# A change to a kernel

A Trainium2 kernel in raw Bass. Each change is traced through the code before it is run; then its result is given, and at the end why.

## The inputs

From the reference program:

~~~python
D_MODEL = 1024
BATCH = 1
SEQ = 512
DEPTH = 2
PLE_DIM = 256
EPS = 1e-6
A_GROUPS = 8
A_WIDTH = D_MODEL
CONV_WIDTH = 3
B_GROUPS = 8
B_WIDTH = D_MODEL
B_GDIM = B_WIDTH // B_GROUPS
B_CHUNK = 128
EVEN_IN = 4 * A_WIDTH + 3 * B_WIDTH
EVEN_MIX = A_WIDTH + B_WIDTH
EVEN_SPLITS = [A_WIDTH, 2 * A_WIDTH, 3 * A_WIDTH, 4 * A_WIDTH,
               4 * A_WIDTH + B_WIDTH, 4 * A_WIDTH + 2 * B_WIDTH]
C_HEADS = 8
C_DQK = D_MODEL // C_HEADS
C_DV = 2 * D_MODEL // C_HEADS
C_QK = C_HEADS * C_DQK
C_WIDTH = C_HEADS * C_DV
C_CHUNK = 128
ODD_IN = 2 * C_QK + 3 * C_WIDTH + 2 * C_HEADS
ODD_SPLITS = [C_QK, 2 * C_QK, 2 * C_QK + C_WIDTH, 2 * C_QK + 2 * C_WIDTH, 2 * C_QK + 3 * C_WIDTH]
N_EVEN = (DEPTH + 1) // 2
N_ODD = DEPTH // 2
kernel_name = 'hybrid_conv_gmlp_mlstm_trunk'
_drawn_inputs = setup_inputs
def setup_inputs(seed: int = 0) -> dict:
    key = jax.random.key(seed)
    ks = jax.random.split(key, 20)
    def nrm(k, shape, scale):
        return scale * jax.random.normal(k, shape, jnp.float32)
    f_bias = jnp.linspace(3.0, 6.0, C_HEADS, dtype=jnp.float32)
    b_if = jnp.concatenate([nrm(ks[16], (N_ODD, C_HEADS), 0.1),
                            f_bias[None, :] + nrm(ks[17], (N_ODD, C_HEADS), 0.1)], axis=-1)
    return {
        'x': nrm(ks[0], (BATCH, SEQ, D_MODEL), 1.0),
        'p': nrm(ks[1], (DEPTH, BATCH, SEQ, PLE_DIM), 1.0),
        'pre_g': 1.0 + nrm(ks[2], (DEPTH, D_MODEL), 0.02),
        'post_g': 1.0 + nrm(ks[3], (DEPTH, D_MODEL), 0.02),
        'ple_g': 1.0 + nrm(ks[4], (DEPTH, D_MODEL), 0.02),
        'w_ple': nrm(ks[5], (DEPTH, PLE_DIM, D_MODEL), PLE_DIM ** -0.5),
        'w_ple_gate': nrm(ks[6], (DEPTH, D_MODEL, D_MODEL), D_MODEL ** -0.5),
        'even_w_in': nrm(ks[7], (N_EVEN, D_MODEL, EVEN_IN), D_MODEL ** -0.5),
        'even_conv_w': nrm(ks[8], (N_EVEN, CONV_WIDTH, A_WIDTH), CONV_WIDTH ** -0.5),
        'even_ln_g': 1.0 + nrm(ks[9], (N_EVEN, B_WIDTH), 0.02),
        'even_ln_b': nrm(ks[10], (N_EVEN, B_WIDTH), 0.02),
        'even_w_s': nrm(ks[11], (N_EVEN, B_GROUPS, B_CHUNK, B_CHUNK), B_CHUNK ** -0.5),
        'even_b_s': nrm(ks[12], (N_EVEN, B_CHUNK, B_GROUPS), 0.1),
        'even_w_out': nrm(ks[13], (N_EVEN, EVEN_MIX, D_MODEL), EVEN_MIX ** -0.5),
        'odd_w_in': nrm(ks[14], (N_ODD, D_MODEL, ODD_IN), D_MODEL ** -0.5),
        'odd_b_if': b_if,
        'odd_mh_g': 1.0 + nrm(ks[15], (N_ODD, C_HEADS, C_DV), 0.02),
        'odd_w_out': nrm(ks[18], (N_ODD, C_WIDTH, D_MODEL), C_WIDTH ** -0.5),
    }
def setup_inputs(seed=0):
    import zlib
    import numpy as np
    out = dict(_drawn_inputs(seed))
    spreads = {}
    factors = {'ple_g': 28.867, 'even_ln_g': 15.351, 'even_ln_b': 15.567, 'odd_mh_g': 26.342}
    for name, (base, spread) in spreads.items():
        noise = np.random.default_rng([zlib.crc32(name.encode()), seed]).standard_normal(out[name].shape)
        drawn = base * np.exp(spread * noise) if base else spread * noise
        out[name] = __import__('jax').numpy.asarray(drawn.astype(out[name].dtype))
    for name, factor in factors.items():
        out[name] = (out[name] * factor).astype(out[name].dtype)
    return out
~~~

## The kernel

This version passes the check below. Parts that the changes do not touch are left out, as marked.

~~~python
import concourse.bass as bass
from concourse import mybir
F32 = mybir.dt.float32
F32R = mybir.dt.float32r
ACT = mybir.ActivationFunctionType
ALU = mybir.AluOpType
P = 128
SEQ = 512
D = 1024
TILES = SEQ // P
KD = D // P
PLE = 256
WIDE = 2048
HEADS = 8
DV = 256
EPS = 1e-6
SLOT = 2048
NEVER = -1e30
UNITS = 7
ORDER_FIRST = (1, 2, 5, 6, 3, 7, 4)
ORDER = (1, 5, 6, 3, 2, 7, 4)
L_PLACE = {p: k for k, p in enumerate(ORDER)}
RING = 3
ROWS_IN = 4 * UNITS
KIND = "vaaaabb"
STEPS = [(u, p) for u in range(UNITS) for p in (ORDER if u else ORDER_FIRST)]
STEP = {what: g for g, what in enumerate(STEPS)}
LN_AT = {(1, 3): (0,), (1, 4): (1,), (2, 1): (2,), (2, 3): (3,), (3, 1): (4,), (3, 3): (5,), (4, 1): (6,),
# ... lines 29 to 42 stand in the diff
S_OV0 = S_GATE[0] + 4
S_GIF = S_OV0 + 2
S_QK0 = S_GIF + 1
S_PAIR = S_QK0 + 2
S_OUT[1] = S_PAIR + 3 * 8 + 4
S_PLE[1] = S_OUT[1] + 8
S_GATE[1] = S_PLE[1] + 1
SLOTS = S_GATE[1] + 4
N_OUT = [0, 0]
N_PLE = [N_OUT[0] + 8, 0]
N_GATE = [N_PLE[0] + 8, 0]
N_OV0 = N_GATE[0] + 8
N_GIF = N_OV0 + 4
N_QK0 = N_GIF + 1
N_PAIR = N_QK0 + 4
N_OUT[1] = N_PAIR + 3 * 16 + 8
N_PLE[1] = N_OUT[1] + 8
N_GATE[1] = N_PLE[1] + 8
def slot_ends():
    ends, halves = [], 0
    def half():
        nonlocal halves
        halves += 1
        ends.append((HALF, halves))
    def full(n):
        ends.append((PRODUCT, n))
    def tail(l):
        for nb in range(2):
            for _ in range(3):
                half()
            full(N_OUT[l] + 4 * nb + 4)
        full(N_PLE[l] + 8)
        for nb in range(2):
            half()
            full(N_GATE[l] + 4 * nb + 4)
    tail(0)
    half()
    full(N_OV0 + 4)
    full(N_GIF + 1)
    full(N_QK0 + 2)
    full(N_QK0 + 4)
    for j in range(4):
        for k in range(4):
            full(N_PAIR + 16 * j + 2 * k + 2)
        if j < 3:
            half()
            full(N_PAIR + 16 * j + 12)
            full(N_PAIR + 16 * j + 14)
            full(N_PAIR + 16 * j + 16)
    tail(1)
    return ends
HALF, PRODUCT = range(2)
# ... lines 95 to 107 left out
def trunk(nc, x, p_in, slots, g_rows, ln_rows, w_mix, b_mix, conv_w, gate_bias, head_g, out):
# ... lines 109 to 192 left out
    sem = nc.alloc_semaphore
# ... lines 194 to 204 left out
    dve_freed = sem("dve_freed")
    ident_ready = sem("ident_ready")
    const_ready = sem("const_ready")
    pre_sum = sem("pre_sum")
    post_sum = sem("post_sum")
    pool_step = sem("pool_step")
    pre_rstd = sem("pre_rstd")
    post_rstd = sem("post_rstd")
    ln_rstd = sem("ln_rstd")
    head_rstd = sem("head_rstd")
    scaled_ready = sem("scaled_ready")
    xt_ready = sem("xt_ready")
    xhi_ready = sem("xhi_ready")
    xlo_ready = sem("xlo_ready")
    pt_ready = sem("pt_ready")
    phi_ready = sem("phi_ready")
    plo_ready = sem("plo_ready")
    h_ready = sem("h_ready")
    gated_ready = sem("gated_ready")
    silu_in = sem("silu_in")
    ln_stats = sem("ln_stats")
    vst_ready = sem("vst_ready")
    mix_ready = sem("mix_ready")
    wt_ready = sem("wt_ready")
    y_ready = sem("y_ready")
    dve_step = sem("dve_step")
    act_step = sem("act_step")
    gif_ready = sem("gif_ready")
    gif_act = sem("gif_act")
    rows_ready = sem("rows_ready")
    rowst_ready = sem("rowst_ready")
    sc_ready = sem("sc_ready")
    rm_ready = sem("rm_ready")
    scores_ready = sem("scores_ready")
    isc_ready = sem("isc_ready")
    arg_ready = sem("arg_ready")
    exp_ready = sem("exp_ready")
    kw_ready = sem("kw_ready")
    probs_ready = sem("probs_ready")
    dstate_ready = sem("dstate_ready")
    state_ready = sem("state_ready")
    num_ready = sem("num_ready")
    num_used = sem("num_used")
    msq_ready = sem("msq_ready")
    hc_ready = sem("hc_ready")
    yt_ready = sem("yt_ready")
    x_raw_in = sem("x_raw_in")
    v_raw_in = sem("v_raw_in")
    y_raw_in = sem("y_raw_in")
    z_raw_in = sem("z_raw_in")
    ln_in = sem("ln_in")
# ... lines 256 to 264 stand in the diff
    first_sum = sem("first_sum")
    first_rstd = sem("first_rstd")
    first_scaled = sem("first_scaled")
    first_xt = sem("first_xt")
    lhs_hi = {p: sem(f"lhs_hi{p}") for p in (1, 2, 4, 5, 6, 3, 7)}
    lhs_lo = {p: sem(f"lhs_lo{p}") for p in (1, 2, 4, 5, 6, 3, 7)}
    full_ready = {p: sem(f"full{p}_ready") for p in (11, 21, 12, 5, 7, 6, 3)}
    b_copied = sem("b_copied")
    s5_copied = sem("s5_copied")
    c_made = sem("c_made")
    s5_made = sem("s5_made")
    a_free = sem("a_free")
    b_free = sem("b_free")
    c_free = sem("c_free")
    s5_free = sem("s5_free")
    ac_ready = sem("ac_ready")
    tanh_ready = sem("tanh_ready")
    zt_ready = sem("zt_ready")
    gt_ready = sem("gt_ready")
    conv_ready = sem("conv_ready")
    tap_ready = sem("tap_ready")
    scales_ready = sem("scales_ready")
    y32_a = sem("y32_a")
    y32_b = sem("y32_b")
    ln_done = sem("ln_done")
    yb_ready = sem("yb_ready")
    ybt_ready = sem("ybt_ready")
    yhi_ready = sem("yhi_ready")
    warm = sem("warm")
    def wait_slot_used(eng, s, i, per_step):
        kind, value = SLOT_END[s]
        stride = 0
        if per_step:
            kind2, value2 = SLOT_END[s + per_step]
            assert kind2 == kind
            stride = value2 - value
        eng.wait_ge(half_used if kind == HALF else product_ready, stride * i + value)
    block = nc.Block()
    block.__enter__()
    def a_of(tp):
        return bank[tp]
    def b_of(tp):
        return bank[2 + tp]
    def c_of(tp):
        return bank[4 + tp]
    def split_done(u, p):
        return 2 * STEP[u, p] + 2
    def s5_used(u, tp):
        return 2 * (u - 1) + tp + 1
    @block.sync
    def _(sp):
        def load(s, r, wait=True):
            if wait:
                sp.wait_ge(lo_ready, 2 * s - 2)
            sp.dma_start(raw[:, r], slots[s + ROWS_IN] if isinstance(s, int) else
                         slots[bass.ds(s + ROWS_IN, 1)].rearrange("a p n -> (a p) n")).then_inc(raw_in[r], 16)
        def row(dst, src, done):
            sp.dma_start(dst[:, :], src.to_broadcast([P, D])).then_inc(done, 16)
        def block_in(u, row, b, landed):
            sp.dma_start(raw7[:, b], slots[4 * u + row]).then_inc(landed, 16)
        sp.dma_start(h[:, 0], x[0:P, :]).then_inc(x_in[0], 16)
        row(g_first, g_rows[0:1, :], g_in)
        sp.dma_start(h[:, 1], x[P:2 * P, :]).then_inc(x_in[1], 16)
        block_in(0, B11, BX, x_raw_in)
        for t in range(2, TILES):
            sp.dma_start(h[:, t], x[t * P:(t + 1) * P, :]).then_inc(x_in[t], 16)
        block_in(0, B21, BZ, z_raw_in)
        block_in(0, B12, BV, v_raw_in)
        block_in(0, B22, BY, y_raw_in)
        sp.dma_start(wt[:, :, :], w_mix).then_inc(const_in, 16)
        sp.dma_start(b_tok[:, :], b_mix).then_inc(const_in, 16)
        sp.dma_start(conv_sb[:, :, :], conv_w).then_inc(const_in, 16)
        sp.dma_start(head_g_sb[:, :], head_g).then_inc(const_in, 16)
        sp.dma_start(bias_sb[0:8, :], gate_bias[0:8, :]).then_inc(const_in, 16)
        sp.dma_start(bias_sb[32:40, :], gate_bias[8:16, :]).then_inc(const_in, 16)
        sp.wait_ge(first_scaled, TILES)
        sp.wait_ge(warm, 1)
        row(ln_g, ln_rows[0:1, :], ln_in)
# ... lines 343 to 355 stand in the diff
            if u == 0:
                sp.wait_ge(w7_lo_ready, split_done(0, 3))
# ... lines 358 to 364 stand in the diff
                load(0, 0, wait=False)
                load(1, 1, wait=False)
        sp.wait_ge(w7_lo_ready, split_done(UNITS - 1, 4))
        def loads(first, last):
            steps = (last - first) // 2
            with sp.Fori(0, steps) as i:
                for r in range(2):
                    load(2 * i + (first + r), (first + r) % 2)
            for s in range(first + 2 * steps, last):
                load(s, s % 2)
        def tail(l):
            sp.dma_start(p_sb[:, :, :], p_in[l].rearrange("(t q) c -> q t c", q=P)).then_inc(tail_in, 16)
            row(g_post, g_rows[3 * l + 1:3 * l + 2, :], tail_in)
            row(g_ple, g_rows[3 * l + 2:3 * l + 3, :], tail_in)
        tail(0)
        load(2, 0)
        load(3, 1)
        sp.wait_ge(y_ready, 16)
        for t in range(TILES):
            sp.dma_start(h[:, t], x[t * P:(t + 1) * P, :]).then_inc(h_in, 16)
        row(g_pre, g_rows[3:4, :], g_pre_in)
        loads(4, S_OUT[1] + 4)
        sp.wait_ge(y_ready, 32)
        tail(1)
        loads(S_OUT[1] + 4, SLOTS)
        for half in range(2):
            c = slice(half * SEQ, (half + 1) * SEQ)
            for t in range(TILES):
                sp.wait_ge(gated_ready, 8 + (4 * half + t) + 1)
                sp.dma_start(out[t * P:(t + 1) * P, c], h[:, t, c]).then_inc(stored, 16)
        sp.wait_ge(stored, 16 * 2 * TILES)
    @block.gpsimd
    def _(pool):
        steps = [0]
        def link(ins):
            ins.then_inc(pool_step, 1)
            steps[0] += 1
            pool.wait_ge(pool_step, steps[0])
        link(pool.memset(ident[:, :], 0.0))
        pool.affine_select(out=ident[:, :], in_=ident[:, :], compare_op=ALU.not_equal, fill=1.0, base=0,
                           pattern=[[-1, P]], channel_multiplier=1).then_inc(ident_ready, 1)
        pool.memset(minus_half[:, :], -0.5).then_inc(const_ready, 1)
        pool.memset(eps_tile[:, :], EPS).then_inc(const_ready, 1)
        pool.wait_ge(const_ready, 2)
        def rstd_of(ready, count, first, second, dst, done):
            pool.wait_ge(ready, count)
            link(pool.tensor_tensor(dst, first, second, ALU.add))
            link(pool.tensor_scalar(dst, dst, 1.0 / D, EPS, ALU.mult, ALU.add))
            pool.tensor_tensor(dst, dst, minus_half[:, 0:1], ALU.pow).then_inc(done, 1)
        def pre(e):
            count = 2 * e + 2 if e // 4 != 1 else 12 + e - 4 + 1
            rstd_of(pre_sum, count, sums[:, 2 * e:2 * e + 1], sums[:, 2 * e + 1:2 * e + 2],
                    rstds[:, e:e + 1], pre_rstd)
        def post(l, t):
            c = 32 + 8 * l + 2 * t
            rstd_of(post_sum, 8 * l + 4 + t + 1, sums[:, c:c + 1], sums[:, c + 1:c + 2],
                    rstds[:, 16 + 4 * l + t:17 + 4 * l + t], post_rstd)
# ... lines 422 to 439 stand in the diff
                    first_rstd)
        pool.wait_ge(const_in, 16 * 6)
# ... lines 442 to 453 stand in the diff
            post(l, 0)
            post(l, 1)
            pre(e)
            post(l, 2)
            pre(e + 1)
            post(l, 3)
            pre(e + 2)
            pre(e + 3)
        tail_norms(0)
        for t in range(TILES):
            pre(4 + t)
        pool.wait_ge(gated_ready, 8)
        link(pool.memset(mask[:, :], 0.0))
        pool.affine_select(out=mask[:, :], in_=mask[:, :], compare_op=ALU.is_ge, fill=NEVER, base=0,
                           pattern=[[1, P]], channel_multiplier=-1).then_inc(wt_ready, 1)
        fixed_steps = steps[0]
        with pool.Fori(0, HEADS // 2) as j:
            for a in range(2):
                pool.wait_ge(msq_ready, 2 * j + (a + 1))
                pool.tensor_tensor(msq[:, a], msq[:, a], eps_tile[:, 0:4], ALU.add).then_inc(pool_step, 1)
                pool.wait_ge(pool_step, 2 * j + (fixed_steps + a + 1))
                pool.tensor_tensor(msq[:, a], msq[:, a], minus_half[:, 0:4], ALU.pow).then_inc(head_rstd, 1)
        steps[0] += HEADS
        tail_norms(1)
    @block.scalar
    def _(act):
        def hi(s, i=0, per_step=0):
            r = s % 2
            act.wait_ge(raw_in[r], 8 * per_step * i + (8 * s + 16 - 8 * r))
            if isinstance(s, int) and s < 2:
                act.wait_ge(prod_done, 2 * (7 * UNITS - 3 + s) + 2)
            else:
                wait_slot_used(act, s - 2, i, per_step)
            for half in range(2):
                c = slice(half * SLOT // 2, (half + 1) * SLOT // 2)
                act.activation(w_hi[:, r, c], raw[:, r, c], ACT.Copy).then_inc(hi_ready, 1)
        def h_square(e, t, half):
            square_any(h[:, t, half * SEQ:(half + 1) * SEQ], sums[:, 2 * e + half:2 * e + half + 1], pre_sum)
        last = {}
        def square_any(src, dst, done):
            if last:
                act.wait_ge(last["sem"], last["n"])
            act.activation(square[:, 0:SEQ], src, ACT.Square, accum_out=dst).then_inc(done, 1)
            count[id(done)] = count.get(id(done), 0) + 1
            last.update(sem=done, n=count[id(done)])
        count = {}
        def x_high(e, t):
            for q in range(2):
                act.wait_ge(xt_ready, 2 * e + q + 1)
                act.activation(x_hi[:, 4 * q:4 * q + 4, t * P:(t + 1) * P],
                               bank[norm_bank(e, t) + q][:, :].rearrange("p (k c) -> p k c", k=4),
                               ACT.Copy).then_inc(xhi_ready, 1)
        def hi7(g):
            u, p = STEPS[g]
            if p == 1:
                act.wait_ge(x_raw_in, 16 * (u + 1))
            if p == 2:
                act.wait_ge(z_raw_in, 16 * (u + 1))
            if p == 3:
# ... lines 513 to 519 stand in the diff
            for half in range(2):
# ... lines 521 to 528 stand in the diff
            for half in range(2):
                c = 24 + 2 * t + half
                square_any(h[:, t, half * SEQ:(half + 1) * SEQ], sums[:, c:c + 1], first_sum)
        def four(q):
            return q[:, :].rearrange("p (k c) -> p k c", k=4)
        def left(t, q, p, full):
            b = bank[(6 if t % 2 == 0 else 4) + q]
            at = slice((t % 2) * P, (t % 2 + 1) * P)
            act.wait_ge(first_xt, 2 * t + q + 1)
            if p:
                act.activation(l_hi[:, L_PLACE[p], :, at], four(b), ACT.Copy).then_inc(lhs_hi[p], 1)
            if full:
                dst = {11: f11, 12: f12, 21: f21}[full]
                act.activation(dst[:, :, at], four(b), ACT.Copy).then_inc(full_ready[full], 1)
        def left_sum(p, src):
            act.wait_ge(full_ready[p], 2 if p == 5 else 1)
            act.activation(l_hi[:, L_PLACE[p]], src[:, :, :], ACT.Copy).then_inc(lhs_hi[p], 1)
        x_squares(0)
        x_squares(1)
        left(0, 0, 1, 11)
        left(0, 1, 2, 12)
        hi7(0)
        x_squares(2)
        left(1, 0, 1, 11)
        left(1, 1, 2, 12)
        x_squares(3)
        left(2, 0, None, 21)
        left(2, 1, 4, None)
        hi7(1)
        left(3, 0, None, 21)
        left(3, 1, 4, None)
        def b_copy(u, tp):
            act.wait_ge(prod_done, 2 * STEP[u, 1] + tp + 1)
            if u:
                act.wait_ge(b_free, 2 * (u - 1) + tp + 1)
            else:
                act.wait_ge(warm, 1)
            act.activation(b_of(tp)[:, :], a_of(tp)[:, :], ACT.Copy).then_inc(b_copied, 1)
        def s5_copy(u, tp):
            act.wait_ge(prod_done, 2 * STEP[u, 5] + tp + 1)
            if u:
                act.wait_ge(s5_made if u == 1 else s5_free, s5_used(max(u - 1, 1), tp))
            act.activation(s5[:, tp], c_of(tp)[:, :], ACT.Copy).then_inc(s5_copied, 1)
        def v_copy0(src, p, first, tile, tp, done):
            act.wait_ge(prod_done, 2 * STEP[0, p] + tp + 1)
            act.activation(v_even[:, first:first + 4, tile, :], four(src(tp)), ACT.Copy).then_inc(done, 1)
        def ac_copy(u, p, src, tp):
            act.wait_ge(prod_done, 2 * STEP[u, p] + tp + 1)
            if p == 4:
                act.wait_ge(a_free, 2 * u + tp + 1)
            elif u > 1:
                act.wait_ge(b_free, 2 * (u - 1) + tp + 1)
# ... lines 581 to 608 left out
        def y_high(tile):
# ... lines 610 to 613 left out
            if tile < 14:
                act.wait_ge(prod_done, 2 * (7 * (UNITS - 1) + tile // 2) + 2)
            else:
                act.wait_ge(s5_free, s5_used(UNITS - 1, 1))
# ... lines 618 to 637 left out
        for u in range(1, UNITS):
            was, now = KIND[u - 1], KIND[u]
            for k in range(7):
# ... lines 641 to 666 left out
                if u == UNITS - 1 and k >= 3:
                    mixed(k - 3)
                if 7 * u + k + 2 < 7 * UNITS:
# ... lines 670 to 672 left out
                if u == UNITS - 1 and k >= 1:
                    y_high(2 * k - 2)
                    y_high(2 * k - 1)
        for tp in range(2):
            wide_tanh(UNITS - 1, 4, b_of, tp)
# ... lines 678 to 796 left out
        def pair(j, more):
# ... lines 798 to 833 left out
            if more:
# ... lines 835 to 842 left out
        assert S_PAIR % 2 == 0
        act.wait_ge(pre_sum, 16)
        with act.Fori(0, 3) as j:
            pair(j, True)
        pair(3, False)
        act.wait_ge(probs_ready, HEADS)
        tail(1)
    @block.vector
    def _(dve):
        def lo(s, i=0, per_step=0):
            r = s % 2
            if isinstance(s, int) and s < 2:
                dve.wait_ge(prod_done, 2 * (7 * UNITS - 3 + s) + 2)
            else:
                wait_slot_used(dve, s - 2, i, per_step)
            for half in range(2):
                c = slice(half * SLOT // 2, (half + 1) * SLOT // 2)
                dve.wait_ge(hi_ready, 2 * per_step * i + (2 * s + half + 1))
                dve.tensor_tensor(w_lo[:, r, c], raw[:, r, c], w_hi[:, r, c].bitcast(F32),
                                  ALU.subtract).then_inc(lo_ready, 1)
        own = {"n": 0, "i": 0, "stride": 0}
        def step(ins):
            ins.then_inc(dve_step, 1)
            own["n"] += 1
            dve.wait_ge(dve_step, own["i"] * own["stride"] + own["n"])
        def enter(i, stride):
            own.update(i=i, stride=stride, start=own["n"])
        def leave(passes):
            assert own["n"] - own["start"] == own["stride"], own
            own.update(i=0, n=own["start"] + passes * own["stride"], stride=0)
        def normalise(e, t, g):
            dve.wait_ge(pre_rstd, e + 1)
            if e % 4 >= 2:
                dve.wait_ge(xt_ready, 2 * e - 2)
            dve.scalar_tensor_tensor(scaled[:, t % 2], h[:, t], rstds[:, e:e + 1], g[:, :], ALU.mult,
                                     ALU.mult).then_inc(scaled_ready, 1)
        def x_low(e, t):
            for q in range(2):
                dve.wait_ge(xhi_ready, 2 * e + q + 1)
                at = (slice(None), slice(4 * q, 4 * q + 4), slice(t * P, (t + 1) * P))
                dve.tensor_tensor(x_lo[at], bank[norm_bank(e, t) + q][:, :].rearrange("p (k c) -> p k c", k=4),
                                  x_hi[at].bitcast(F32), ALU.subtract).then_inc(xlo_ready, 1)
        def lo7(g):
            if g >= RING:
                dve.wait_ge(prod_done, 2 * (g - RING) + 2)
            for half in range(2):
                c = slice(half * SLOT // 2, (half + 1) * SLOT // 2)
                dve.wait_ge(w7_hi_ready, 2 * g + half + 1)
                dve.tensor_tensor(w7_lo[:, g % RING, c], raw7[:, source(*STEPS[g]), c],
                                  w7_hi[:, g % RING, c].bitcast(F32), ALU.subtract).then_inc(w7_lo_ready, 1)
        def add(u, p, dst, one, two, done):
# ... lines 894 to 907 stand in the diff
            add(0, 5, BA, BX, BV, s5_sum)
        def first_norm(t):
            dve.wait_ge(first_rstd, t + 1)
            if t >= 2:
                dve.wait_ge(first_xt, 2 * t - 2)
            dve.scalar_tensor_tensor(scaled[:, t % 2], h[:, t], rstds[:, 12 + t:13 + t], g_first[:, :], ALU.mult,
                                     ALU.mult).then_inc(first_scaled, 1)
        def four(q):
            return q[:, :].rearrange("p (k c) -> p k c", k=4)
        def left(t, q, p):
            b = bank[(6 if t % 2 == 0 else 4) + q]
            at = slice((t % 2) * P, (t % 2 + 1) * P)
            dve.wait_ge(lhs_hi[p], t % 2 + 1)
            if p in (1, 2):
                dve.wait_ge(full_ready[11 if p == 1 else 12], t + 1)
            dve.tensor_tensor(l_lo[:, L_PLACE[p], :, at], four(b), l_hi[:, L_PLACE[p], :, at].bitcast(F32),
                              ALU.subtract).then_inc(lhs_lo[p], 1)
        def less(t):
            b = bank[(6 if t % 2 == 0 else 4) + 1]
            at = slice((t % 2) * P, (t % 2 + 1) * P)
            dve.wait_ge(full_ready[21], t % 2 + 1)
            dve.wait_ge(first_xt, 2 * t + 2)
            dve.tensor_tensor(f5[:, :, at], f21[:, :, at], four(b), ALU.subtract).then_inc(full_ready[5], 1)
        def left_sum(p, src):
            dve.wait_ge(lhs_hi[p], 1)
            dve.tensor_tensor(l_lo[:, L_PLACE[p]], src[:, :, :], l_hi[:, L_PLACE[p]].bitcast(F32),
                              ALU.subtract).then_inc(lhs_lo[p], 1)
        dve.wait_ge(g_in, 16)
        first_norm(0)
        first_norm(1)
        left(0, 0, 1)
        left(0, 1, 2)
        lo7(0)
        first_norm(2)
        left(1, 0, 1)
        left(1, 1, 2)
        first_norm(3)
        left(2, 1, 4)
        less(2)
        lo7(1)
        left(3, 1, 4)
        less(3)
        def c_make(u, tp):
            dve.wait_ge(s5_copied, 2 * u + tp + 1)
            dve.wait_ge(prod_done, 2 * STEP[u, 6] + tp + 1)
            dve.tensor_tensor(c_of(tp)[:, :], s5[:, tp], b_of(tp)[:, :], ALU.subtract).then_inc(c_made, 1)
        def s5_make(u, tp):
            dve.wait_ge(prod_done, 2 * STEP[u, 7] + tp + 1)
            dve.wait_ge(c_made, 2 * u + tp + 1)
            if KIND[u] == "v":
                dve.tensor_tensor(v_even[:, 4:8, 2 + tp, :], s5[:, tp].rearrange("p (g c) -> p g c", g=4),
# ... lines 959 to 965 left out
        def ln_apply(n):
# ... lines 967 to 973 left out
            dve.scalar_tensor_tensor(v, v, rstds[:, 32 + t:33 + t], b, ALU.mult, ALU.add).then_inc(ln_done, 1)
# ... lines 975 to 979 left out
        def g_make(u, src, tp, t, done):
            dve.wait_ge(tanh_ready, 4 * (u - 1) + t + 1)
            if u > 1:
                dve.wait_ge(gt_ready, 2 * (u - 1))
            step(dve.scalar_tensor_tensor(th_a[:, t], th_a[:, t], 1.0, src[:, 0:2 * P], ALU.add, ALU.mult))
            dve.tensor_tensor(g_tok[:, t], th_a[:, t], src[:, 2 * P:4 * P], ALU.mult).then_inc(done, 1)
        def conv(n):
            f = n % 2
            dve.wait_ge(conv_ready, n + 1)
            dst = y32[:, n]
            for tap in (1, 0):
                step(dve.scalar_tensor_tensor(dst, conv_in[:, f, tap:tap + SEQ], conv_sb[:, tap, n:n + 1], dst,
                                              ALU.mult, ALU.add))
            dve.wait_ge(gt_ready, n + 1)
            dve.tensor_tensor(dst, dst, bank[7][:, :], ALU.mult).then_inc(y32_a, 1)
        def wide_silu(u, src, tp, t, done):
            dve.wait_ge(tanh_ready, 4 * (u - 1) + t + 1)
            dve.scalar_tensor_tensor(th_b[:, tp], th_b[:, tp], 1.0, src(tp)[:, :], ALU.add,
                                     ALU.mult).then_inc(done, 1)
        def gu_make(u, src, tp, t, ready, done):
            dve.wait_ge(ready, 2 * u + tp + 1)
            dve.tensor_tensor(gu[:, t], th_b[:, tp], src, ALU.mult).then_inc(done, 1)
        def mix_make(g):
            dve.wait_ge(mix_ready, g + 1)
            if g >= 2:
                dve.wait_ge(ybt_ready, g - 1)
            if g % 4 == 0:
                u = UNITS - 2 + g // 4
                dve.wait_ge(c_free, 2 * u + 2)
                dve.wait_ge(s5_free, s5_used(u, 1))
            dve.scalar_tensor_tensor(yb[:, g % 2].rearrange("p (n c) -> p n c", n=TILES), four(bank[6]),
                                     b_tok[:, g:g + 1], gu[:, :, (g % 4) * P:(g % 4 + 1) * P], ALU.add,
                                     ALU.mult).then_inc(yb_ready, 1)
        def y_low(tile):
            dve.wait_ge(yhi_ready, tile + 1)
            dve.tensor_tensor(y0_tiles(tile, 1)[1], y32[:, tile:tile + 1],
                              y0_tiles(tile, 1)[0].bitcast(F32), ALU.subtract).then_inc(y_ready, 1)
        for k in range(7):
            if k == 0:
                s5_add()
                left_sum(5, f5)
                dve.wait_ge(full_ready[11], 2)
                dve.wait_ge(full_ready[5], 2)
                dve.tensor_tensor(f21[:, :, :], f11[:, :, :], f21[:, :, :], ALU.subtract).then_inc(full_ready[7], 1)
                dve.wait_ge(full_ready[7], 1)
                dve.tensor_tensor(f11[:, :, :], f5[:, :, :], f11[:, :, :], ALU.subtract).then_inc(full_ready[6], 1)
                dve.wait_ge(full_ready[6], 1)
                dve.wait_ge(full_ready[12], 2)
                dve.tensor_tensor(f12[:, :, :], f11[:, :, :], f12[:, :, :], ALU.add).then_inc(full_ready[3], 1)
                left_sum(6, f11)
                left_sum(3, f12)
            if k == 4:
                c_make(0, 1)
            if k == 6:
# ... lines 1034 to 1040 stand in the diff
                dve.tensor_scalar(conv_sb[:, :, :], conv_sb[:, :, :], 0.5, None, ALU.mult).then_inc(scales_ready, 1)
                dve.wait_ge(scales_ready, 1)
                step(dve.tensor_scalar(head_g_sb[:, :], head_g_sb[:, :], 0.25, None, ALU.mult))
                dve.wait_ge(first_xt, 2 * TILES)
                step(dve.memset(conv_in[:, :, 0:2], 0.0))
            if k == 3:
                c_make(0, 0)
            if k == 4:
                for tp in range(2):
                    stats(0, tp, a_free, tp + 1)
# ... lines 1051 to 1057 stand in the diff
            was, now = KIND[u - 1], KIND[u]
            for k in range(7):
                g = 7 * u + k
                if k == 3:
                    c_make(u, 1)
                if k == 6:
                    s5_make(u, 1)
                if was == "a" and k == 0:
                    for tp in range(2):
                        z_make(u - 1, b_of, tp, 2 + tp, b_free)
                if g + 2 < 7 * UNITS:
                    lo7(g + 2)
                else:
                    lo(k - 5)
                if k == 0:
                    for tp in range(2):
                        if was == "v":
                            stats(0, 2 + tp, b_free, tp + 1)
                            stats(1, 2 + tp, s5_made, tp + 1)
                        elif was == "a":
                            g_make(u - 1, s5[:, tp], tp, 2 + tp, s5_free)
                        else:
                            wide_silu(u - 1, b_of, tp, 2 + tp, b_free)
                            gu_make(u - 1, s5[:, tp], tp, 2 + tp, b_free, s5_free)
                    if was == "v":
                        dve.wait_ge(dve_step, own["n"])
                        for t in range(TILES):
                            dve.bn_aggr(bn_mv[:, t], bn_out[:, t]).then_inc(ln_stats, 1)
                if k == 2:
                    c_make(u, 0)
                if k == 4 and now == "a":
                    for tp in range(2):
                        g_make(u, c_of(tp), tp, tp, c_free)
                if was == "a" and k in (2, 4):
                    conv(2 * (u - 2) + (k - 2) // 2)
                for n in LN_AT.get((u, k), ()):
                    ln_apply(n)
                if u == UNITS - 1 and 2 <= k <= 5:
                    mix_make(k - 2)
                if k == 5:
                    for tp in range(2):
                        if now == "a":
                            z_make(u, a_of, tp, tp, a_free)
                        else:
# ... lines 1102 to 1109 stand in the diff
                if u == UNITS - 1 and k >= 1:
                    y_low(2 * k - 2)
                    y_low(2 * k - 1)
        for tp in range(2):
            wide_silu(UNITS - 1, b_of, tp, 2 + tp, b_free)
            gu_make(UNITS - 1, s5[:, tp], tp, 2 + tp, b_free, s5_free)
        def split_y(f, tile, src):
            at = bass.ds(tile, 1)
            step(dve.tensor_scalar(y_hi[:, at, :].rearrange("p a t -> p (a t)"), src, 1.0, None, ALU.mult))
            dve.tensor_tensor(y_lo[:, at, :].rearrange("p a t -> p (a t)"), src,
                              y_hi[:, at, :].rearrange("p a t -> p (a t)").bitcast(F32),
                              ALU.subtract).then_inc(y_ready, 1)
        def tail(l):
            s = S_OUT[l]
            for q in range(4):
                if l == 0 and q == 0:
                    mix_make(4)
                lo(s + q + 2)
                if l == 0 and q == 0:
                    mix_make(5)
                    y_low(12)
                    mix_make(6)
                    y_low(13)
                    mix_make(7)
                    y_low(14)
                    y_low(15)
                if l == 1:
                    odd_tail(q)
            for q in range(2):
                dve.wait_ge(phi_ready, 2 * l + q + 1)
                dve.tensor_tensor(p_lo[:, q, :], bank[6 + q][:, :], p_hi[:, q, :].bitcast(F32),
                                  ALU.subtract).then_inc(plo_ready, 1)
            for q in range(4, 7):
                lo(s + q + 2)
            dve.wait_ge(tail_in, 48 * (l + 1))
            if l == 0:
                dve.wait_ge(h_in, 16 * TILES)
            def residual(t):
                dve.wait_ge(post_rstd, 4 * l + t + 1)
                for nb in range(2):
                    c = slice(nb * SEQ, (nb + 1) * SEQ)
                    dve.scalar_tensor_tensor(term[:, c], bank[4 * nb + t][:, :],
                                             rstds[:, 16 + 4 * l + t:17 + 4 * l + t], g_post[:, c], ALU.mult,
                                             ALU.mult).then_inc(dve_freed, 1)
                dve.wait_ge(dve_freed, V_OUT[l] + 2 * t + 2)
                dve.tensor_tensor(h[:, t], h[:, t], term, ALU.add).then_inc(h_ready, 1)
                dve.wait_ge(h_ready, 4 * l + t + 1)
            term = gated[:, :, :].rearrange("p a c -> p (a c)")
            e = 8 * l
            residual(0)
            residual(1)
# ... lines 1161 to 1173 left out
            def gate(nb, t):
# ... lines 1175 to 1177 left out
                step(dve.scalar_tensor_tensor(gated[:, k % 2], tanh_g[:, k % 2], 1.0, ple[:, t, c], ALU.add,
                                              ALU.mult))
                dve.scalar_tensor_tensor(h[:, t, c], gated[:, k % 2], 0.5, h[:, t, c], ALU.mult,
                                         ALU.add).then_inc(gated_ready, 1)
# ... lines 1182 to 1222 left out
        step(dve.tensor_scalar(rows[:, R_I], bank[2][0:8, :], bias_sb[0:8, :], None, ALU.add))
        dve.tensor_scalar(rows[:, R_F], bank[2][32:40, :], bias_sb[32:40, :], None, ALU.add)\
# ... lines 1225 to 1232 left out
        for n in range(TILES):
            step(dve.tensor_tensor_scan(rows[:, R_B, chunk[n]], rows[:, R_ONE, chunk[n]], rows[:, R_F, chunk[n]],
                                        0.0, ALU.mult, ALU.add))
        step(dve.tensor_tensor(rows[:, R_C], rows[:, R_I], rows[:, R_B], ALU.subtract))
        step(dve.memset(m_prev[:, :], 0.0))
        for n in range(TILES):
# ... lines 1239 to 1241 left out
            step(dve.tensor_tensor(m_prev[:, n + 1:n + 2], rows[:, R_M, end:end + 1], rows[:, R_B, end:end + 1],
                                   ALU.add))
            step(dve.tensor_scalar(rows[:, R_X, chunk[n]], rows[:, R_M, chunk[n]], -1.0, m_prev[:, n:n + 1],
                                   ALU.mult, ALU.add))
# ... lines 1246 to 1269 left out
        def pair(j, more):
            def weights(a):
# ... lines 1272 to 1278 left out
                for n in range(TILES):
                    ins = dve.scalar_tensor_tensor(expo[:, n * P:(n + 1) * P], bank[4][:, n * P:(n + 1) * P],
                                                   sc[:, SC_C, n, head], mask[:, :], ALU.add, ALU.add)
# ... lines 1282 to 1289 left out
            def states(a):
                for n, b in enumerate(STATE_BANK):
# ... lines 1292 to 1294 left out
                    else:
                        dve.wait_ge(state_ready, 6 * j + (3 * a + n))
                        dve.scalar_tensor_tensor(state[:, n], state[:, n - 1], sc[:, SC_D, n - 1, bass.ds(2 * j + a, 1)],
                                                 bank[b][:, 0:DV + 1], ALU.mult, ALU.add).then_inc(state_ready, 1)
            def z_gate(a):
                for f in range(2):
                    dve.wait_ge(silu_in, 4 * j + (2 * a + f + 1))
                    dve.scalar_tensor_tensor(tanh_z[:, f], tanh_z[:, f], 1.0, bank[2 + f][:, :], ALU.add,
                                             ALU.mult).then_inc(dve_freed, 1)
                    dve.wait_ge(dve_freed, 4 * j + (V_PAIR + 2 * a + f + 1))
                    dve.scalar_tensor_tensor(gates[:, 2 * a + f], tanh_o[:, f], 1.0, tanh_z[:, f], ALU.add,
# ... lines 1306 to 1338 left out
            if more:
# ... lines 1340 to 1359 left out
    def _(pe):
# ... lines 1361 to 1427 left out
        def product(u, p, tp):
# ... lines 1429 to 1449 left out
            for k in range(4):
                if tp == 0 and k % 2 == 0:
                    pe.wait_ge(w7_lo_ready, 2 * g + k // 2 + 1)
# ... lines 1453 to 1505 left out
        for g in range(1, 7 * UNITS):
# ... lines 1507 to 1510 left out
            if u == UNITS - 1:
# ... lines 1512 to 1517 left out
        def tail(l):
            s = S_OUT[l]
            for nb in range(2):
                for q in range(4):
# ... lines 1522 to 1530 left out
                    for t in range(TILES):
                        if q == 0 and nb == 0 and l == 0:
                            pe.wait_ge(a_free if t < 2 else b_free, 2 * (UNITS - 1) + t % 2 + 1)
                        if q == 0 and nb == 1 and l == 0 and t < 2:
                            pe.wait_ge(c_free, 2 * (UNITS - 1) + t + 1)
# ... lines 1536 to 1629 left out
        def pair(j, more):
# ... lines 1631 to 1686 left out
            if not more:
# ... lines 1688 to 1734 left out
        for half in (slice(0, SEQ), slice(SEQ, D)):
# ... lines 1736 to 1794 left out
~~~

## The check

Each version is built for the chip and then run in the instruction-level simulator with its race detector on. The run must end, and the outputs must be finite and agree with the reference within bounds. A version can fail by a data race, a semaphore race, a deadlock, NaN or inf, wrong values, a read of memory that it has not written, or a refusal by the build. The simulator fills memory that was never written with NaN and refuses most reads of bytes that still belong to an earlier tile.

## Change 1, to the kernel above

~~~diff
--- before.py
+++ after.py
@@ -29,14 +29,14 @@
          (4, 3): (7,)}
 BX, BV, BA, BY, BZ = range(5)
 B11, B12, B21, B22 = range(4)
-def x_buffer(u):
-    return BV if u % 2 else BX
+def sum_buffer(u):
+    return BV if u % 2 else BA
 def source(u, p):
-    if p in (1, 6, 4):
-        return x_buffer(u)
+    if p in (5, 6, 4):
+        return sum_buffer(u)
     if p == 7 and u == 0:
         return BV
-    return {5: BA, 3: BY, 7: BY, 2: BZ}[p]
+    return {1: BX, 3: BY, 7: BY, 2: BZ}[p]
 S_OUT = [0, 0]
 S_PLE = [S_OUT[0] + 8, 0]
 S_GATE = [S_PLE[0] + 1, 0]
@@ -256,9 +256,8 @@
     h_in = sem("h_in")
     g_pre_in = sem("g_pre_in")
     s5_sum = sem("s5_sum")
-    s6_sum = sem("s6_sum")
-    added_in = {5: sem("s5_added_in"), 7: sem("s7_added_in"), 4: sem("s4_added_in")}
-    a_in = sem("a_raw_in")
+    added_in = {5: sem("s5_added_in"), 6: sem("s6_added_in"), 7: sem("s7_added_in"), 4: sem("s4_added_in")}
+    a_in = [sem("a_raw_in0"), sem("a_raw_in1")]
     w7_hi_ready = sem("w7_hi_ready")
     w7_lo_ready = sem("w7_lo_ready")
     prod_done = sem("prod_done")
@@ -343,13 +342,14 @@
         row(ln_b, ln_rows[1:2, :], ln_in)
         for u in range(UNITS):
             more = u + 1 < UNITS
-            if more:
-                sp.wait_ge(s6_sum, 2 * u + 2)
-                sp.wait_ge(w7_lo_ready, split_done(u, 5))
-                block_in(u + 1, B12, BA, a_in)
             if u and more:
                 sp.wait_ge(w7_lo_ready, split_done(u - 1, 4))
-                block_in(u + 1, B11, x_buffer(u + 1), x_raw_in)
+                block_in(u + 1, B12, sum_buffer(u + 1), a_in[u % 2])
+            if more:
+                sp.wait_ge(w7_lo_ready, split_done(u, 1))
+                if u == 0:
+                    sp.wait_ge(s5_sum, 2)
+                block_in(u + 1, B11, BX, x_raw_in)
             sp.wait_ge(w7_lo_ready, split_done(u, 2))
             if more:
                 block_in(u + 1, B21, BZ, z_raw_in)
@@ -358,7 +358,7 @@
                 block_in(1, B22, BY, y_raw_in)
             sp.wait_ge(w7_lo_ready, split_done(u, 7))
             if u == 0:
-                block_in(1, B11, x_buffer(1), x_raw_in)
+                block_in(1, B12, sum_buffer(1), a_in[0])
             elif more:
                 block_in(u + 1, B22, BY, y_raw_in)
             else:
@@ -422,18 +422,18 @@
         def add_in(u, row, b, done):
             pool.dma_start(raw7[:, b], slots[4 * u + row], accum_op=ALU.add).then_inc(done, 16)
         def late_sums(u):
+            pool.wait_ge(w7_lo_ready, split_done(u, 5))
+            add_in(u, B22, sum_buffer(u), added_in[6])
+            if u == 0:
+                add_in(0, B22, BV, added_in[7])
             pool.wait_ge(w7_lo_ready, split_done(u, 6))
-            add_in(u, B21, x_buffer(u), added_in[4])
-            if u == 0:
-                pool.wait_ge(s5_sum, 2)
-                add_in(0, B22, BV, added_in[7])
-            else:
+            add_in(u, B21, sum_buffer(u), added_in[4])
+            if u:
                 pool.wait_ge(w7_lo_ready, split_done(u, 3))
-                pool.wait_ge(s6_sum, 2 * u + 2)
                 add_in(u, B12, BY, added_in[7])
             if u + 1 < UNITS:
-                pool.wait_ge(a_in, 16 * (u + 1))
-                add_in(u + 1, B11, BA, added_in[5])
+                pool.wait_ge(a_in[u % 2], 16 * (u // 2 + 1))
+                add_in(u + 1, B11, sum_buffer(u + 1), added_in[5])
         for t in range(TILES):
             c = 24 + 2 * t
             rstd_of(first_sum, 2 * t + 2, sums[:, c:c + 1], sums[:, c + 1:c + 2], rstds[:, 12 + t:13 + t],
@@ -442,12 +442,13 @@
         pool.affine_select(out=wt[:, :, :], in_=wt[:, :, :], compare_op=ALU.is_ge, fill=0.0, base=0,
                            pattern=[[0, 8], [1, P]], channel_multiplier=-1).then_inc(wt_ready, 1)
         late_sums(0)
+        late_sums(1)
         for t in range(TILES):
             pool.wait_ge(ln_stats, t + 1)
             link(pool.tensor_scalar(rstds[:, 32 + t:33 + t], bn_mv[:, t, 1:2], 1.0, EPS, ALU.mult, ALU.add))
             pool.tensor_tensor(rstds[:, 32 + t:33 + t], rstds[:, 32 + t:33 + t], minus_half[:, 0:1],
                                ALU.pow).then_inc(ln_rstd, 1)
-        for u in range(1, UNITS):
+        for u in range(2, UNITS):
             late_sums(u)
         def tail_norms(l):
             e = 8 * l
@@ -513,7 +514,7 @@
                 act.wait_ge(y_raw_in, 16 * (u + 1))
             if p == 5 and u:
                 act.wait_ge(added_in[5], 16 * u)
-            if p in (7, 4):
+            if p in (6, 7, 4):
                 act.wait_ge(added_in[p], 16 * (u + 1))
             if g >= RING:
                 act.wait_ge(prod_done, 2 * (g - RING) + 2)
@@ -521,8 +522,6 @@
                 c = slice(half * SLOT // 2, (half + 1) * SLOT // 2)
                 if p == 5 and u == 0:
                     act.wait_ge(s5_sum, half + 1)
-                if p == 6:
-                    act.wait_ge(s6_sum, 2 * u + half + 1)
                 act.activation(w7_hi[:, g % RING, c], raw7[:, source(u, p), c], ACT.Copy).then_inc(w7_hi_ready, 1)
         def x_squares(t):
             act.wait_ge(x_in[t], 16)
@@ -894,14 +893,6 @@
             for half in range(2):
                 c = slice(half * SLOT // 2, (half + 1) * SLOT // 2)
                 dve.tensor_tensor(raw7[:, dst, c], raw7[:, one, c], raw7[:, two, c], ALU.add).then_inc(done, 1)
-        def s6_add(u):
-            if u:
-                dve.wait_ge(added_in[5], 16 * u)
-            else:
-                dve.wait_ge(s5_sum, 2)
-            dve.wait_ge(y_raw_in, 16 * (u + 1))
-            dve.wait_ge(w7_lo_ready, split_done(u, 1))
-            add(u, 6, x_buffer(u), BA, BY, s6_sum)
         def s5_add():
             dve.wait_ge(x_raw_in, 16)
             dve.wait_ge(v_raw_in, 16)
@@ -1034,7 +1025,6 @@
                 s5_make(0, 1)
             lo7(k + 2)
             if k == 0:
-                s6_add(0)
                 left_sum(7, f21)
             if k == 1:
                 dve.wait_ge(const_in, 16 * 6)
@@ -1051,7 +1041,6 @@
             if k == 5:
                 s5_make(0, 0)
             if k == 6:
-                s6_add(1)
                 for tp in range(2):
                     stats(1, tp, c_free, tp + 1)
         for u in range(1, UNITS):
@@ -1102,8 +1091,6 @@
                             wide_silu(u, a_of, tp, tp, a_free)
                     s5_make(u, 0)
                 if k == 6:
-                    if u + 1 < UNITS:
-                        s6_add(u + 1)
                     for tp in range(2):
                         if now == "b":
                             gu_make(u, c_of(tp)[:, :], tp, tp, a_free, c_free)
~~~

### Trace

1. Hunks in order.
 - `x_buffer` becomes `sum_buffer` (BV for odd u, BA for even u); it now serves p = 5, 6, 4, and p = 1 always reads BX.
 - Semaphores: `s6_sum` goes, `added_in[6]` comes, `a_in` becomes a pair.
 - SP: B12 goes to `sum_buffer(u+1)`, B11 to BX, with changed waits; unit 1's B12 is loaded after `split_done(0, 7)`.
 - Pool: `late_sums` accumulates B22 (p6), B21 (p4), B12 into BY (p7), then B11 (p5 of the next unit). `late_sums(1)` moves ahead of the LN rstd loop.
 - ACT: `hi7` waits `added_in[6]` and no longer `s6_sum`.
 - DVE: `s6_add` and its three calls go.

2. Arithmetic. Before: s5 = B11+B12 in BA, s6 = s5+B22, s4 = s6+B21, s7 = B22+B12. After, unit 0: BA = BX+BV by `s5_add`, then +B22, then +B21 in place; BV += B22 gives s7. For u ≥ 1: B12 lands, +B11 = s5, +B22 = s6, +B21 = s4; BY = B22+B12 = s7. `source` gives the matching buffers for each p. The sums agree up to fp32 rounding.

3. Step numbers. Unit 0 uses (1,2,5,6,3,7,4), so `split_done` = 2, 4, 6, 8, 10, 12, 14. Unit 1 uses (1,5,6,3,2,7,4) from g = 7: 16, 18, 20, 22, 24, 26, 28. Unit 6: p2 = 94, p7 = 96, p4 = 98.

4. Unit 0, Pool. Is dropping `pool.wait_ge(s5_sum, 2)` before the BV accumulate safe? Pool waits `w7_lo_ready` 6, whose last increments come from `lo7(2)` on DVE. That waits `w7_hi_ready` 6, and `hi7(2)` waited `s5_sum` for each half. So BX and BV have been read, and BA has been read by both ACT and DVE, before either accumulate starts. The B22 accumulates into BA and BV have separate semaphores. B21 goes into BA after 8, that is after `lo7(3)`, and `hi7(3)` waited `added_in[6]` 16. The Trainium skill on DMA says an accumulate reads its destination and writes it later, so another write in between is lost; here each accumulate on one buffer starts only after the previous one's full 16 was observed.

5. Unit 0, SP. B11 of unit 1 enters BX after `split_done(0,1)` = 2 and `s5_sum` 2, which close its two readers (step 1 and `s5_add`). `s5_add`'s own wait on `x_raw_in` 16 also precedes that second increment. BY is refilled after 10: `s6_add` is gone, and the p3 split is its only remaining reader. B12 enters BV after 12, the p7 split, which itself followed `added_in[7]`.

6. Removed block `s6_add`. Its waits were `added_in[5]`/`s5_sum`, `y_raw_in` and `split_done(u,1)`. The first is carried by Pool's `split_done(u,5)`; the B22 operand now comes from DRAM, so `y_raw_in` is no longer needed there; BX is not the destination any more. It did not use `step`, so `own["n"]` is unaffected.

7. Unit 1. Pool waits `a_in[0]` ≥ 16, adds B11 into BV, `added_in[5]` = 16, and `hi7(8)` waits 16*1. At 18 it adds B22 (`added_in[6]` = 32, `hi7(9)` waits 32); at 20, B21; at 22, B12 into BY, after the p3 split read it. Then `a_in[1]` ≥ 16 and B11 into BA for unit 2. SP filled BA after 14, the last read of BA in unit 0.

8. Middle and last trips. u = 3: `a_in[1]` second fill, wait 16*(3//2+1) = 32. u = 4: `a_in[0]` third fill, 48. u = 5: `a_in[1]` third fill, 48. u = 6 loads nothing and skips the wait. Could two fills on one semaphore mix? The fill issued in SP's pass u+2 waits `split_done(u+1, 4)`. That follows p5 of unit u+1, hence `added_in[5]`, hence Pool's wait on the earlier fill. Adjacent fills can both be in flight, but they use different semaphores.

9. `x_raw_in` is raised once per pass after `split_done(u,1)`, whose `hi7` waited 16*(u+1). `added_in[4]`, `[6]` and `[7]` rise again only after a later unit's split, past ACT's wait. No mixed increments appear.

10. Deadlock around LN. DVE at (1,0) runs `lo7(9)` before it makes `ln_stats`; `hi7(9)` needs `added_in[6]` 32. If Pool sat in the LN loop first, that would be a cycle, but `late_sums(1)` now precedes it. It needs `w7_lo_ready` 18, 20, 22: `lo7(8)` at (0,6), `lo7(9)` at (1,0), `lo7(10)` at (1,1), and `a_in[1]` from SP after 14. `ln_apply(0)` comes at (1,3), after all of these; the p7 accumulate that `lo7(12)` needs is also issued by then. `late_sums(2)` starts after LN, wanted by `lo7(16)` at (2,0), and LN's Pool part needs only `ln_stats` from (1,0). No cycle.

11. Start-up: `hi7(3)` needs `added_in[6]`, hence Pool past `first_sum` and `const_in`. ACT's squares come before `hi7(1)`, and SP issues the constants without depending on products. `lo7(2)` comes at k = 0, before it is needed. ACT's unit-0 loop is left out, but the old `hi7(3)` also needed DVE work placed after `lo7(2)`.

12. End of unit 6. `load(0, 0, wait=False)` and `load(1, 1, wait=False)` go out after `split_done(6,7)` = 96, while p4 (g = 48) is still to be split, now from BA instead of BX. Does `raw` share bytes with `raw7`? `hi` waits `prod_done` for g = 46 and 47 for w_hi slots 0 and 1, which hints that w_hi shares ring slots 1 and 2, so sharing is plausible here too. If `raw` covered BA, this would be a race with `hi7(48)`. If it covered BY and BZ, both are free at 96: p2 ended at 94 and p7 at 96. The allocation is left out, so this stays a risk, not a finding. The wait on p7 fits BY being one of the two.

13. Other overlaps in unit 6: `y_high` waits match freed l_hi places and s5, not raw7. `tail(0)` follows `split_done(6,4)`, after which every raw7 buffer is free.

14. Legality: the new accumulates keep the form and engine of `add_in`, a Pool DMA with `accum_op`, which the Trainium skill on DMA assigns to SWDGE. Semaphores grow by one net.

15. Weighing: every printed read and write of the five buffers is ordered and the counts close. The riskiest printed access is the chain of accumulates into `sum_buffer(u)`, closed by `split_done(u, 5)` and `split_done(u, 6)`. The remaining doubt is the unseen placement of `raw` against BA. A pass is expected; a data race at the end of unit 6 is the alternative.

Verdict before the run: it passes the check (chance of passing: 77 in 100).

### Result

The version passed the check. It also gave the right result on a Trainium2 chip.

## Why change 1 passed

A near version deadlocked:

~~~text
DeadlockException: Deadlock detected!
simulate(): machine quiescent with 23 timeline(s) still parked — deadlock:
  core 0 I-169: parked on SemWait { wait: SyncWait { sync_type: semaphore, id: 176, ant_name: Some("w7_lo_ready"), wait_mode: sem_ge_imm, wait_value: Some(24), wait_reg: None }, receive_overhead_ns: 0 }
  core 0 I-1904: parked on SemWait { wait: SyncWait { sync_type: semaphore, id: 175, ant_name: Some("w7_hi_ready"), wait_mode: sem_ge_imm, wait_value: Some(19), wait_reg: None }, receive_overhead_ns: 7 }
[cut]
~~~

From that version to this one:

~~~diff
--- before.py
+++ after.py
@@ -443,4 +443,5 @@
                            pattern=[[0, 8], [1, P]], channel_multiplier=-1).then_inc(wt_ready, 1)
         late_sums(0)
+        late_sums(1)
         for t in range(TILES):
             pool.wait_ge(ln_stats, t + 1)
@@ -448,5 +449,5 @@
             pool.tensor_tensor(rstds[:, 32 + t:33 + t], rstds[:, 32 + t:33 + t], minus_half[:, 0:1],
                                ALU.pow).then_inc(ln_rstd, 1)
-        for u in range(1, UNITS):
+        for u in range(2, UNITS):
             late_sums(u)
         def tail_norms(l):
~~~

The riskiest point is Pool's queue order at the start of unit 1. The step-6 weights are no longer made by DVE in `s6_add(1)`. ACT's `hi7(9)` now waits `added_in[6]` ≥ 32, and its second 16 comes from `late_sums(1)`. DVE runs `lo7(9)` at u = 1, k = 0, before the `bn_aggr` calls that raise `ln_stats`.

The near version put `late_sums(1)` behind Pool's `pool.wait_ge(ln_stats, t + 1)`, which closes a cycle: Pool waits for DVE, DVE for ACT, ACT for Pool. The message fits. `w7_hi_ready` 19 is 2·9 + 0 + 1, the first half of g = 9, so I-1904 is likely DVE in `lo7(9)`. `w7_lo_ready` 24 is `split_done(1, 2)`, likely SP waiting downstream.

In the passing version `late_sums(1)` stands ahead of that loop. Its split waits are 18, 20 and 22, met by `lo7(8)`, `lo7(9)` and `lo7(10)`, and none of them needs LN results. Its `a_in[1]` load needs only split 14. `ln_apply(0)` comes at (1, 3), so LN can follow. The rule comes from the code: a blocked in-order queue cannot issue the DMA that its own wait depends on.

The trace in hindsight. The forecast was right. Step 10 decided it: it named the very cycle that the near version ran into, with `hi7(9)` needing `added_in[6]` 32, and closed it with "`late_sums(1)` now precedes it". Step 11 rested on ACT's unit-0 loop, which is left out. Step 12 left open whether `raw` shares bytes with BA while p4 (g = 48) is still to be split, and step 13 leaned on partly printed `y_high` code. The pass shows that the simulator found no race or deadlock in these places; the placement of `raw` itself is still unprinted.

To carry over. When work moves from one engine's queue to another's, list the waits that already stand ahead of it on the new queue, and check that none needs a result that is made only after the moved work completes.
